# Filler matmuls on TensorE in the waiting spots of the MoE routing phase

A Trainium2 kernel in raw Bass, reviewed for correctness before it was run.

## The reference

~~~python
import math
import jax, jax.numpy as jnp
from jax import lax
import numpy as np
D_MODEL = 1024
BATCH = 1
SEQ = 256
DEPTH = 2
DN_ALPHA = (2 * DEPTH) ** 0.25
DN_BETA = (8 * DEPTH) ** -0.25
LN_EPS = 1e-5
CONV_WIDTH = D_MODEL // 2
CONV_GROUPS = 8
CONV_TAPS = 3
LRU_WIDTH = D_MODEL // 2
LRU_HEADS = 8
LRU_HEAD_DIM = LRU_WIDTH // LRU_HEADS
LRU_CONV_TAPS = 4
LRU_C = 8.0
L0_IN_COLS = 3 * CONV_WIDTH + 2 * LRU_WIDTH
N_HEADS = 16
HEAD_DIM = 64
N_KV_GROUPS = 4
HEADS_PER_GROUP = N_HEADS // N_KV_GROUPS
KV_WIDTH = N_KV_GROUPS * HEAD_DIM
CMP_STRIDE = 16
CMP_BLOCK = 2 * CMP_STRIDE
CMP_HIDDEN = 256
SEL_BLOCK = 64
N_SEL = 16
WINDOW = 512
Q_BLOCK = 128
ROPE_THETA = 10000.0
L1_IN_COLS = N_HEADS * HEAD_DIM + 6 * KV_WIDTH + 3 * N_HEADS
FORCE = 1e4
NEG = -1e30
TINY = 1e-30
N_GROUPS = 4
EXPERTS_PER_GROUP = 8
N_EXPERTS = N_GROUPS * EXPERTS_PER_GROUP
TOP_K = 2
EXPERT_FF = 512
MOE_BLOCK = 256
kernel_name = "hybrid_conv_rglru_nsa_hiermoe_deepnorm"
F32 = jnp.float32
def _layernorm(x, g, b):
    xf = x.astype(F32)
    mu = jnp.mean(xf, -1, keepdims=True)
    var = jnp.mean(jnp.square(xf - mu), -1, keepdims=True)
    y = (xf - mu) * lax.rsqrt(var + LN_EPS)
    return (y * g.astype(F32) + b.astype(F32)).astype(x.dtype)
def _causal_dwconv(x, w):
    taps, S = w.shape[0], x.shape[1]
    xp = jnp.pad(x, ((0, 0), (taps - 1, 0), (0, 0)))
    y = xp[:, 0:S] * w[0]
    for k in range(1, taps):
        y = y + xp[:, k:k + S] * w[k]
    return y
def _rglru(xc, w_a, b_a, w_x, b_x, lam):
    Bn, S, C = xc.shape
    xh = xc.reshape(Bn, S, LRU_HEADS, LRU_HEAD_DIM)
    r = jax.nn.sigmoid((jnp.einsum('bshi,hij->bshj', xh, w_a).reshape(Bn, S, C) + b_a).astype(F32))
    i = jax.nn.sigmoid((jnp.einsum('bshi,hij->bshj', xh, w_x).reshape(Bn, S, C) + b_x).astype(F32))
    log_a = -LRU_C * r * jax.nn.softplus(-lam.astype(F32))
    a = jnp.exp(log_a)
    mult = jnp.sqrt(jnp.maximum(-jnp.expm1(2.0 * log_a), 0.0))
    u = mult * i * xc.astype(F32)
    def comb(left, right):
        a1, b1 = left
        a2, b2 = right
        return a1 * a2, a2 * b1 + b2
    _, h = lax.associative_scan(comb, (a, u), axis=1)
    return h.astype(xc.dtype)
def _even_mixer(x, w_in, conv_w, lru_conv_w, lru_conv_b, w_a, b_a, w_x, b_x, lam, w_out):
    z = x @ w_in
    W = CONV_WIDTH
    bg, cg, hc, gate, xl = jnp.split(z, [W, 2 * W, 3 * W, 3 * W + LRU_WIDTH], axis=-1)
    y_conv = bg * _causal_dwconv(cg * hc, conv_w)
    xc = _causal_dwconv(xl, lru_conv_w) + lru_conv_b
    y_lru = _rglru(xc, w_a, b_a, w_x, b_x, lam) * jax.nn.gelu(gate)
    return jnp.concatenate([y_conv, y_lru], axis=-1) @ w_out
def _rope(x, cos, sin):
    xf = x.astype(F32)
    x1, x2 = jnp.split(xf, 2, axis=-1)
    c = cos[None, :, None, :]
    s = sin[None, :, None, :]
    return jnp.concatenate([x1 * c - x2 * s, x2 * c + x1 * s], axis=-1).astype(x.dtype)
def _masked_softmax(s, mask):
    s = jnp.where(mask, s, NEG)
    s = s - jnp.max(s, axis=-1, keepdims=True)
    p = jnp.exp(s) * mask
    return p / jnp.maximum(jnp.sum(p, axis=-1, keepdims=True), TINY)
def _compress(k, pe, w1, w2):
    Bn, S, G, dk = k.shape
    ch = k.reshape(Bn, S // CMP_STRIDE, CMP_STRIDE, G, dk)
    blocks = jnp.concatenate([ch[:, :-1], ch[:, 1:]], axis=2)
    blocks = blocks + pe[None, None, :, None, :]
    flat = blocks.transpose(0, 1, 3, 2, 4).reshape(Bn, blocks.shape[1], G, CMP_BLOCK * dk)
    return jax.nn.gelu(flat @ w1) @ w2
def _nsa_mixer(x, w_in, cmp_k_pe, cmp_k_w1, cmp_k_w2, cmp_v_pe, cmp_v_w1, cmp_v_w2, w_out):
    Bn, S, _ = x.shape
    G, R, dk = N_KV_GROUPS, HEADS_PER_GROUP, HEAD_DIM
    z = x @ w_in
    qd = N_HEADS * HEAD_DIM
    cuts = [qd + j * KV_WIDTH for j in range(7)]
    q, kc, vc, ks, vs, kw, vw, gl = jnp.split(z, cuts, axis=-1)
    q = q.reshape(Bn, S, N_HEADS, dk)
    kc, vc, ks, vs, kw, vw = [t.reshape(Bn, S, G, dk) for t in (kc, vc, ks, vs, kw, vw)]
    pos = jnp.arange(S, dtype=F32)
    inv = ROPE_THETA ** (-jnp.arange(0, dk, 2, dtype=F32) / dk)
    ang = pos[:, None] * inv[None, :]
    cos, sin = jnp.cos(ang), jnp.sin(ang)
    q = _rope(q, cos, sin)
    kc = _rope(kc, cos, sin)
    ks = _rope(ks, cos, sin)
    kw = _rope(kw, cos, sin)
    gates = jax.nn.sigmoid(gl.astype(F32)).reshape(Bn, S, G, R, 3)
    kcmp = _compress(kc, cmp_k_pe, cmp_k_w1, cmp_k_w2)
    vcmp = _compress(vc, cmp_v_pe, cmp_v_w1, cmp_v_w2)
    n_cmp = kcmp.shape[1]
    n_slc = S // SEL_BLOCK
    n_top = min(N_SEL, n_slc)
    ksb = ks.reshape(Bn, n_slc, SEL_BLOCK, G, dk).transpose(0, 3, 1, 2, 4)
    vsb = vs.reshape(Bn, n_slc, SEL_BLOCK, G, dk).transpose(0, 3, 1, 2, 4)
    kwp = jnp.pad(kw, ((0, 0), (WINDOW, 0), (0, 0), (0, 0)))
    vwp = jnp.pad(vw, ((0, 0), (WINDOW, 0), (0, 0), (0, 0)))
    c_start = jnp.arange(n_cmp) * CMP_STRIDE
    j_idx = jnp.arange(n_slc)
    j_start = j_idx * SEL_BLOCK
    overlap = ((c_start[:, None] < j_start[None, :] + SEL_BLOCK)
               & (c_start[:, None] + CMP_BLOCK > j_start[None, :])).astype(F32)
    scale = HEAD_DIM ** -0.5
    bidx = jnp.arange(Bn)[:, None, None, None]
    gidx = jnp.arange(G)[None, :, None, None]
    def block(qi):
        qs = qi * Q_BLOCK
        t = qs + jnp.arange(Q_BLOCK)
        qb = lax.dynamic_slice_in_dim(q, qs, Q_BLOCK, 1).reshape(Bn, Q_BLOCK, G, R, dk)
        gb = lax.dynamic_slice_in_dim(gates, qs, Q_BLOCK, 1)
        s_c = jnp.einsum('bqgrd,bcgd->bgrqc', qb, kcmp).astype(F32) * scale
        m_c = (c_start + CMP_BLOCK - 1)[None, :] <= t[:, None]
        p_c = _masked_softmax(s_c, m_c)
        o_c = jnp.einsum('bgrqc,bcgd->bqgrd', p_c.astype(x.dtype), vcmp)
        imp = jnp.einsum('bgrqc,cj->bgqj', p_c, overlap)
        bt = t // SEL_BLOCK
        forced = ((j_idx[None, :] == 0) | (j_idx[None, :] == bt[:, None])
                  | (j_idx[None, :] == bt[:, None] - 1))
        future = j_idx[None, :] > bt[:, None]
        imp = jnp.where(forced, FORCE, jnp.where(future, -FORCE, imp))
        _, sel = lax.top_k(imp, n_top)
        ksel = ksb[bidx, gidx, sel]
        vsel = vsb[bidx, gidx, sel]
        s_s = jnp.einsum('bqgrd,bgqnkd->bgrqnk', qb, ksel).astype(F32) * scale
        kpos = sel[..., None] * SEL_BLOCK + jnp.arange(SEL_BLOCK)
        m_s = (kpos <= t[None, None, :, None, None]).reshape(Bn, G, 1, Q_BLOCK, n_top * SEL_BLOCK)
        p_s = _masked_softmax(s_s.reshape(Bn, G, R, Q_BLOCK, n_top * SEL_BLOCK), m_s)
        p_s = p_s.reshape(Bn, G, R, Q_BLOCK, n_top, SEL_BLOCK).astype(x.dtype)
        o_s = jnp.einsum('bgrqnk,bgqnkd->bqgrd', p_s, vsel)
        kwb = lax.dynamic_slice_in_dim(kwp, qs, WINDOW + Q_BLOCK, 1)
        vwb = lax.dynamic_slice_in_dim(vwp, qs, WINDOW + Q_BLOCK, 1)
        wpos = qs - WINDOW + jnp.arange(WINDOW + Q_BLOCK)
        m_w = ((wpos[None, :] <= t[:, None]) & (wpos[None, :] > t[:, None] - WINDOW)
               & (wpos[None, :] >= 0))
        s_w = jnp.einsum('bqgrd,bkgd->bgrqk', qb, kwb).astype(F32) * scale
        p_w = _masked_softmax(s_w, m_w).astype(x.dtype)
        o_w = jnp.einsum('bgrqk,bkgd->bqgrd', p_w, vwb)
        o = gb[..., 0:1] * o_c + gb[..., 1:2] * o_s + gb[..., 2:3] * o_w
        return o.astype(x.dtype).reshape(Bn, Q_BLOCK, N_HEADS * dk)
    out = lax.map(block, jnp.arange(S // Q_BLOCK))
    out = out.transpose(1, 0, 2, 3).reshape(Bn, S, N_HEADS * dk)
    return out @ w_out
def _hier_moe(x, w_rg, b_rg, w_re, b_re, w_gate, w_up, w_down):
    Bn, S, D = x.shape
    T = Bn * S
    xf = x.reshape(T, D)
    tok_ar = jnp.arange(T)
    lg = (xf @ w_rg).astype(F32) + b_rg.astype(F32)
    pg = jax.nn.softmax(lg, axis=-1)
    g_star = jnp.argmax(lg, axis=-1)
    p_grp = pg[tok_ar, g_star][:, None]
    le = ((xf @ w_re).astype(F32) + b_re.astype(F32)).reshape(T, N_GROUPS, EXPERTS_PER_GROUP)
    pe = jax.nn.softmax(le[tok_ar, g_star], axis=-1)
    v, idx = lax.top_k(pe, TOP_K)
    w = p_grp * v / jnp.sum(v, axis=-1, keepdims=True)
    e = g_star[:, None] * EXPERTS_PER_GROUP + idx
    A = T * TOP_K
    e_flat = e.reshape(A)
    w_flat = w.reshape(A)
    tok = jnp.repeat(tok_ar, TOP_K)
    order = jnp.argsort(e_flat)
    e_s, tok_s, w_s = e_flat[order], tok[order], w_flat[order]
    counts = jnp.bincount(e_flat, length=N_EXPERTS)
    starts = jnp.cumsum(counts) - counts
    padded = (counts + MOE_BLOCK - 1) // MOE_BLOCK * MOE_BLOCK
    pad_end = jnp.cumsum(padded)
    pad_start = pad_end - padded
    dest = pad_start[e_s] + jnp.arange(A) - starts[e_s]
    n_blocks = -(-A // MOE_BLOCK) + N_EXPERTS
    P = n_blocks * MOE_BLOCK
    xs = jnp.zeros((P, D), x.dtype).at[dest].set(xf[tok_s])
    block_e = jnp.minimum(jnp.searchsorted(pad_end, jnp.arange(n_blocks) * MOE_BLOCK, side='right'),
                          N_EXPERTS - 1)
    def expert_block(args):
        xb, eb = args
        h = jax.nn.silu(xb @ w_gate[eb]) * (xb @ w_up[eb])
        return h @ w_down[eb]
    ys = lax.map(expert_block, (xs.reshape(n_blocks, MOE_BLOCK, D), block_e)).reshape(P, D)
    y = jnp.zeros((T, D), x.dtype).at[tok_s].add(ys[dest] * w_s[:, None].astype(x.dtype))
    return y.reshape(Bn, S, D)
def _moe_params(key, prefix):
    k = jax.random.split(key, 7)
    D = D_MODEL
    return {
        prefix + "router_group_w": jax.random.normal(k[0], (D, N_GROUPS), F32) * D ** -0.5,
        prefix + "router_group_b": jax.random.normal(k[1], (N_GROUPS,), F32) * 0.01,
        prefix + "router_expert_w": jax.random.normal(k[2], (D, N_EXPERTS), F32) * D ** -0.5,
        prefix + "router_expert_b": jax.random.normal(k[3], (N_EXPERTS,), F32) * 0.01,
        prefix + "expert_w_gate": jax.random.normal(k[4], (N_EXPERTS, D, EXPERT_FF), F32) * D ** -0.5,
        prefix + "expert_w_up": jax.random.normal(k[5], (N_EXPERTS, D, EXPERT_FF), F32) * D ** -0.5,
        prefix + "expert_w_down": jax.random.normal(k[6], (N_EXPERTS, EXPERT_FF, D), F32)
        * (EXPERT_FF ** -0.5 * DN_BETA),
    }
def _ln_params(key, prefix):
    k1, k2 = jax.random.split(key)
    return {prefix + "_g": 1.0 + 0.02 * jax.random.normal(k1, (D_MODEL,), F32),
            prefix + "_b": 0.02 * jax.random.normal(k2, (D_MODEL,), F32)}
def setup_inputs(seed: int = 0) -> dict:
    key = jax.random.key(seed)
    ks = jax.random.split(key, 32)
    D = D_MODEL
    p = {}
    p["x"] = jax.random.normal(ks[0], (BATCH, SEQ, D), F32)
    p["l0_w_in"] = jax.random.normal(ks[1], (D, L0_IN_COLS), F32) * D ** -0.5
    p["l0_conv_w"] = jax.random.normal(ks[2], (CONV_TAPS, CONV_WIDTH), F32) * CONV_TAPS ** -0.5
    p["l0_lru_conv_w"] = jax.random.normal(ks[3], (LRU_CONV_TAPS, LRU_WIDTH), F32) * LRU_CONV_TAPS ** -0.5
    p["l0_lru_conv_b"] = jax.random.normal(ks[4], (LRU_WIDTH,), F32) * 0.01
    p["l0_lru_w_a"] = jax.random.normal(ks[5], (LRU_HEADS, LRU_HEAD_DIM, LRU_HEAD_DIM), F32) * LRU_HEAD_DIM ** -0.5
    p["l0_lru_b_a"] = jax.random.normal(ks[6], (LRU_WIDTH,), F32) * 0.01
    p["l0_lru_w_x"] = jax.random.normal(ks[7], (LRU_HEADS, LRU_HEAD_DIM, LRU_HEAD_DIM), F32) * LRU_HEAD_DIM ** -0.5
    p["l0_lru_b_x"] = jax.random.normal(ks[8], (LRU_WIDTH,), F32) * 0.01
    u = jax.random.uniform(ks[9], (LRU_WIDTH,), F32, minval=0.9, maxval=0.999)
    a0 = u ** (1.0 / LRU_C)
    p["l0_lru_lambda"] = jnp.log(a0) - jnp.log1p(-a0)
    p["l0_w_out"] = jax.random.normal(ks[10], (CONV_WIDTH + LRU_WIDTH, D), F32) * (D ** -0.5 * DN_BETA)
    p.update(_ln_params(ks[11], "l0_ln1"))
    p.update(_moe_params(ks[12], "l0_"))
    p.update(_ln_params(ks[13], "l0_ln2"))
    ones_kv = jnp.ones((KV_WIDTH,), F32)
    beta_kv = jnp.full((KV_WIDTH,), DN_BETA, F32)
    col_scale = jnp.concatenate([jnp.ones((N_HEADS * HEAD_DIM,), F32), ones_kv, beta_kv, ones_kv, beta_kv,
                                 ones_kv, beta_kv, jnp.ones((3 * N_HEADS,), F32)])
    p["l1_w_in"] = jax.random.normal(ks[14], (D, L1_IN_COLS), F32) * (D ** -0.5) * col_scale[None, :]
    p["l1_cmp_k_pe"] = jax.random.normal(ks[15], (CMP_BLOCK, HEAD_DIM), F32) * 0.02
    p["l1_cmp_k_w1"] = jax.random.normal(ks[16], (CMP_BLOCK * HEAD_DIM, CMP_HIDDEN), F32) * (CMP_BLOCK * HEAD_DIM) ** -0.5
    p["l1_cmp_k_w2"] = jax.random.normal(ks[17], (CMP_HIDDEN, HEAD_DIM), F32) * CMP_HIDDEN ** -0.5
    p["l1_cmp_v_pe"] = jax.random.normal(ks[18], (CMP_BLOCK, HEAD_DIM), F32) * 0.02
    p["l1_cmp_v_w1"] = jax.random.normal(ks[19], (CMP_BLOCK * HEAD_DIM, CMP_HIDDEN), F32) * (CMP_BLOCK * HEAD_DIM) ** -0.5
    p["l1_cmp_v_w2"] = jax.random.normal(ks[20], (CMP_HIDDEN, HEAD_DIM), F32) * CMP_HIDDEN ** -0.5
    p["l1_w_out"] = jax.random.normal(ks[21], (N_HEADS * HEAD_DIM, D), F32) * (D ** -0.5 * DN_BETA)
    p.update(_ln_params(ks[22], "l1_ln1"))
    p.update(_moe_params(ks[23], "l1_"))
    p.update(_ln_params(ks[24], "l1_ln2"))
    return p
def reference(x,
              l0_w_in, l0_conv_w, l0_lru_conv_w, l0_lru_conv_b, l0_lru_w_a, l0_lru_b_a, l0_lru_w_x,
              l0_lru_b_x, l0_lru_lambda, l0_w_out, l0_ln1_g, l0_ln1_b,
              l0_router_group_w, l0_router_group_b, l0_router_expert_w, l0_router_expert_b,
              l0_expert_w_gate, l0_expert_w_up, l0_expert_w_down, l0_ln2_g, l0_ln2_b,
              l1_w_in, l1_cmp_k_pe, l1_cmp_k_w1, l1_cmp_k_w2, l1_cmp_v_pe, l1_cmp_v_w1, l1_cmp_v_w2,
              l1_w_out, l1_ln1_g, l1_ln1_b,
              l1_router_group_w, l1_router_group_b, l1_router_expert_w, l1_router_expert_b,
              l1_expert_w_gate, l1_expert_w_up, l1_expert_w_down, l1_ln2_g, l1_ln2_b):
    mixers = (
        lambda h: _even_mixer(h, l0_w_in, l0_conv_w, l0_lru_conv_w, l0_lru_conv_b, l0_lru_w_a, l0_lru_b_a,
                              l0_lru_w_x, l0_lru_b_x, l0_lru_lambda, l0_w_out),
        lambda h: _nsa_mixer(h, l1_w_in, l1_cmp_k_pe, l1_cmp_k_w1, l1_cmp_k_w2, l1_cmp_v_pe, l1_cmp_v_w1,
                             l1_cmp_v_w2, l1_w_out),
    )
    norms1 = ((l0_ln1_g, l0_ln1_b), (l1_ln1_g, l1_ln1_b))
    norms2 = ((l0_ln2_g, l0_ln2_b), (l1_ln2_g, l1_ln2_b))
    moes = ((l0_router_group_w, l0_router_group_b, l0_router_expert_w, l0_router_expert_b,
             l0_expert_w_gate, l0_expert_w_up, l0_expert_w_down),
            (l1_router_group_w, l1_router_group_b, l1_router_expert_w, l1_router_expert_b,
             l1_expert_w_gate, l1_expert_w_up, l1_expert_w_down))
    for layer in range(DEPTH):
        x = _layernorm(DN_ALPHA * x + mixers[layer](x), *norms1[layer])
        x = _layernorm(DN_ALPHA * x + _hier_moe(x, *moes[layer]), *norms2[layer])
    return x
_drawn_inputs = setup_inputs
def setup_inputs(seed=0):
    import zlib
    import numpy as np
    out = dict(_drawn_inputs(seed))
    spreads = {}
    factors = {'l0_lru_conv_b': 7.359,
     'l0_lru_b_a': 64.0,
     'l0_lru_b_x': 64.0,
     'l0_router_group_b': 8.0,
     'l0_router_expert_b': 25.598,
     'l1_cmp_k_pe': 31.119,
     'l1_cmp_k_w1': 5.682,
     'l1_cmp_k_w2': 4.39,
     'l1_cmp_v_pe': 23.327,
     'l1_router_group_b': 64.0,
     'l1_router_expert_b': 31.259,
     'l1_ln2_g': 8.158,
     'l1_ln2_b': 7.805,
     'l0_ln2_g': 2.708}
    for name, (base, spread) in spreads.items():
        noise = np.random.default_rng([zlib.crc32(name.encode()), seed]).standard_normal(out[name].shape)
        drawn = base * np.exp(spread * noise) if base else spread * noise
        out[name] = __import__('jax').numpy.asarray(drawn.astype(out[name].dtype))
    for name, factor in factors.items():
        out[name] = (out[name] * factor).astype(out[name].dtype)
    return out
~~~

## The kernel before

This version passed the check below.

Parts that the change does not touch are left out, as marked.

~~~python
import concourse.bass as bass
from concourse import mybir
from contextlib import ExitStack
SEQ, D, FF, NE, NG = 256, 1024, 512, 32, 4
CW = 512
KT = D // 128
NT = SEQ // 128
WIN = 64
NSLOT = 2 * SEQ
NPAD = NSLOT + WIN
NWIN = SEQ // WIN
ALPHA = (2 * 2) ** 0.25
LN_EPS = 1e-5
NH, DK, NKV = 16, 64, 4
NBLK = SEQ // 16 - 1
NB = NBLK + 1
SCALE = DK ** -0.5
TINY = 1e-30
RING = 9
GL = 48
L0_COLS = [4 * CW, 3 * CW, CW, 2 * CW, 0]
L0_UNITS = 7
L1_UNITS = 9
MIX_BASE = [0, L0_UNITS + 3 * NE]
EXP_BASE = [L0_UNITS, L0_UNITS + 3 * NE + L1_UNITS]
L1_COLS = [2, 3, 4, 0, 1]
C_ID, C_UP, C_ONE, C_CAUS, C_IOTA, C_EPS, C_ROW, C_ALPHA = 0, 128, 256, 384, 512, 1024, 1025, 1026
N_CONST = 1154
A_ROPE, A_CMPA, A_CMPM, A_OWN, N_ATT = 0, 128, 160, 192, 200
P_CONV, P_LCONV, P_LCB, P_BA, P_BX, P_LAM = 0, 12, 28, 32, 36, 40
N_PARAM = 44
def program(nc, a, out):
    f32, i32, u32 = mybir.dt.float32, mybir.dt.int32, mybir.dt.uint32
    ALU, ACT, AX = mybir.AluOpType, mybir.ActivationFunctionType, mybir.AxisListType
    ctx = ExitStack()
    with ctx:
        def sb(name, shape, dt=f32):
            return ctx.enter_context(nc.sbuf_tensor(name, shape, dt))
        def sem(name):
            return ctx.enter_context(nc.semaphore(name))
# ... lines 41 to 60 left out
        bank = [ctx.enter_context(nc.psum_tensor(f"bank{i}", [128, 512], f32)) for i in range(8)]
        def w_(lo, n, parts=128, p0=0):
            return work[p0:p0 + parts, lo:lo + n]
        ident, upper, ones = cst[:, C_ID:C_ID + 128], cst[:, C_UP:C_UP + 128], cst[:, C_ONE:C_ONE + 128]
        causal, iota = cst[:, C_CAUS:C_CAUS + 128], cst[:, C_IOTA:C_IOTA + 512]
        catt = w_(12320, N_ATT)
# ... lines 67 to 118 left out
        P = w_(10752, 1536).rearrange("p (n s) -> p n s", n=3)
# ... lines 120 to 122 left out
        GB = [2048, 9600]
        S = {n: sem(n) for n in (
# ... lines 125 to 137 left out
        UNITS = 24
# ... lines 139 to 143 left out
        BLOCK_END = [3, 7, 15, 23]
        PT = [ring[:, (MIX_BASE[1] + 5 + i) % RING, :] for i in range(2)]
        GATHER = [0, 1, 7, 2, 3, 0, 1, 7]
# ... lines 147 to 169 left out
        def _(sp):
# ... lines 171 to 175 left out
            def expert_srcs(L, e):
# ... lines 177 to 179 left out
                return [w[bass.ds(e, 1)].rearrange("o (k p) c -> p (o k) c", p=128) for w in (g, u, d)]
            sp.dma_start(ident, a["consts"][:, C_ID:C_ID + 128]).then_inc(S["ident_loaded"], 16)
            sp.dma_start(x_tok[:, :, :], a["x"][0].rearrange("(t p) d -> p t d", p=128)).then_inc(S["x_loaded"], 16)
            for L in range(2):
# ... lines 184 to 222 left out
                                             (S["pv_done"], 4) if m < 7 else (S["resid_ps"], 8 + m - 4)))
                        load(n, src)
                def expert_loads(e, r):
                    for k, src in enumerate(expert_srcs(L, e)):
                        used = ("gu_done", "gu_done", "down_done")[k]
                        sp.wait_ge(S[used], NE * L + e - 2)
                        load(EXP_BASE[L] + 3 * r + k, src)
                with sp.Fori(0, 9) as i:
                    for r in range(3):
                        e = sp.snap(i * 3 + 3 + r)
                        expert_loads(e, r)
                for e in (30, 31):
                    expert_loads(e, e % 3)
                sp.wait_ge(S["offs_ready"], L + 1)
                most = sp.value_load(mxi[0:1, 0:1], min_val=0, max_val=SEQ)
                with sp.If(most > WIN):
                    v = ovf[L]
                    sp.wait_ge(S["down_done"], NE * L + NE - 1)
                    def again(e):
                        srcs = expert_srcs(L, e)
                        if not (type(e) is int and e == 0):
                            sp.wait_ge(v["down"], e * (NWIN - 1))
                        for k, src in enumerate(srcs):
                            dst = ring[:, slot_of(EXP_BASE[L] + k), :].rearrange("p (k c) -> p k c", k=src.shape[1])
                            sp.dma_start(dst, src).then_inc(v[("gate_in", "up_in", "down_in")[k]], 16)
                    again(0)
                    with sp.Fori(1, NE) as e:
                        again(sp.snap(e + 0))
                    sp.wait_ge(v["down"], NE * (NWIN - 1))
            for t in range(NT):
                for h in range(2):
                    sp.wait_ge(S[("x_half", "x_ready")[h]], 6 + t + 1)
                    cs = slice(512 * h, 512 * h + 512)
                    sp.dma_start(out[0, 128 * t:128 * (t + 1), cs], x_tok[:, t, cs]).then_inc(S["out_done"], 16)
            sp.wait_ge(S["out_done"], 64)
        @block.gpsimd
        def _(pool):
            pool.memset(xl[:, :, 0:3], 0.0).then_inc(S["pads_zeroed"], 1)
            pool.memset(cghc[:, :, 0:2], 0.0).then_inc(S["pads_zeroed"], 1)
            def bcast(src, n):
                return src.rearrange("(o n) -> o n", o=1).to_broadcast([128, n])
            def load_gb(L, which):
                g, b = gb_view(L, which)
                k = f"l{L}_ln{which + 1}"
                pool.dma_start(g, bcast(a[k + "_g"], D)).then_inc(S[("gb1_loaded", "gb2_loaded")[which]], 16)
                pool.dma_start(b, bcast(a[k + "_b"], D)).then_inc(S[("gb1_loaded", "gb2_loaded")[which]], 16)
            for L in range(2):
                if L == 1:
                    pool.wait_ge(S["x_ready"], 4)
                    pool.dma_start(glw, a["l1_w_in"][:, 2560:2608].rearrange("(k p) c -> p k c", p=128)).then_inc(S["l1small_loaded"], 16)
                    for u in range(2):
                        pool.dma_start(w2k[:, :, 64 * u:64 * u + 64], a["l1_cmp_k_w2"].rearrange("(m p) c -> p m c", p=128)).then_inc(S["l1small_loaded"], 16)
                    pool.dma_start(w2v, a["l1_cmp_v_w2"].rearrange("(m p) c -> p m c", p=128)).then_inc(S["l1small_loaded"], 16)
                    pool.dma_start(pe_, a["pe"]).then_inc(S["l1small_loaded"], 16)
                    pool.dma_start(catt, a["att_consts"]).then_inc(S["l1small_loaded"], 16)
                    pool.wait_ge(S["ct_ps"], 4)
                    for n in range(2):
                        pool.memset(blk[n][:, :, :, NBLK], 0.0).then_inc(S["blk_zeroed"], 1)
                    pool.wait_ge(S["blk_ready"], 2)
                    pool.memset(kcbd, 0.0).then_inc(S["kc_zeroed"], 1)
                    pool.wait_ge(S["z1_done"], 10)
                    pool.wait_ge(S["kc_zeroed"], 1)
                    for u in range(2):
                        if u:
                            pool.wait_ge(S["kpad_zeroed"], 1)
                        pool.memset(kpad[64 - 64 * u:128 - 64 * u, :, u], 0.0).then_inc(S["kpad_zeroed"], 1)
                    pool.wait_ge(S["kpad_zeroed"], 2)
                    for n in range(UNITS):
                        k = 4 if n < 8 else 2
                        pool.wait_ge(S["rs_ready"], n + 1)
                        pv = P[:, n % 3, :].rearrange("p (k s) -> p k s", k=k)
                        pool.tensor_tensor(pv, pv, arec[:, n % 3, 0:k].unsqueeze(2).to_broadcast([128, k, 512 // k]),
                                           ALU.mult).then_inc(S["p_scaled"], 1)
                if L == 0:
                    pool.wait_ge(S["ylru_ready"], 4)
                else:
                    pool.wait_ge(S["qT_ps"], 4)
                    pool.wait_ge(S["sc_cmp"], 2)
                load_gb(L, 0)
                pool.dma_start(wr, a[f"wr{L}"].rearrange("(k p) n -> p k n", p=128)).then_inc(S["router_loaded"], 16)
                pool.dma_start(rbias[:, :], bcast(a[f"br{L}"], 36)).then_inc(S["rbias_loaded"], 16)
                pool.wait_ge(S["resid_ps"], 8 * L + 4)
                load_gb(L, 1)
                pool.wait_ge(S["x_ready"], 4 * L + 2)
                pool.wait_ge(S["router_ps"], L + 1)
                pool.memset(xsT[:, :, NSLOT:NPAD], 0.0).then_inc(S["pads_zeroed"], 1)
                for h in range(2):
                    pool.wait_ge(*((S["pads_zeroed"], 3 + L) if h == 0 else (S["sel_zeroed"], 2 * L + 1)))
                    pool.memset(sel[h][64 - 64 * h:128 - 64 * h, :], 0.0).then_inc(S["sel_zeroed"], 1)
                pool.wait_ge(S["gather_ps"], 10 * (L + 1))
                pool.wait_ge(S["gather_act"], 5 * (L + 1))
                pool.wait_ge(S["gather_dve"], 5 * (L + 1))
                pool.wait_ge(S["pads_zeroed"], 3 + L)
                pool.wait_ge(S["offs_ready"], L + 1)
                def window(i, s):
                    off = pool.value_load(offi[0:1, bass.ds(i, 1)], min_val=0, max_val=NSLOT)
                    return lambda: pool.tensor_copy(xw, xsT[:, :, bass.ds(off, WIN)]).then_inc(s, 1)
                window(1, S["xw_ready"])()
                with pool.Fori(2, NE) as e:
                    copy = window(e, S["xw_ready"])
                    pool.wait_ge(S["gu_done"], e + NE * L)
                    copy()
                pool.wait_ge(S["gu_done"], NE * (L + 1))
                most = pool.value_load(mxi[0:1, 0:1], min_val=0, max_val=SEQ)
                with pool.If(most > WIN):
                    with pool.Fori(0, NE) as e:
                        for w in range(1, NWIN):
                            window(e + NE * w, ovf[L]["xw"])()
                            pool.wait_ge(ovf[L]["gu"], e * (NWIN - 1) + w)
        @block.tensor
        def _(pe):
            mm, tr = nc.tensor.matmul, nc.tensor.transpose
            def unit(n, k=KT):
                pe.wait_ge(full[slot_of(n)], arrived(n))
                return ring[:, slot_of(n), :].rearrange("p (k c) -> p k c", k=k)
            def transpose_x(t, count):
                for hf in range(2):
                    pe.wait_ge(S[("x_half", "x_ready")[hf]], count)
                    for c in range(4):
                        last = tr(bank[4 + 2 * t + hf][:, 128 * c:128 * c + 128],
                                  x_tok[:, t, 512 * hf + 128 * c:512 * hf + 128 * c + 128], ident)
                    last.then_inc(S["xT_ps"], 1)
            def project_out(L, src, t, h, ks=range(KT)):
                w = unit(MIX_BASE[L] + (5 if L == 0 else 7) + h)
                for k in ks:
                    last = mm(resid(2 * L, t, h), src[t][:, k, :], w[:, k, :], start=(k == 0), stop=(k == KT - 1))
                if ks[-1] == KT - 1:
                    last.then_inc(S["resid_ps"], 1)
            def mixer0():
                pe.wait_ge(S["x_loaded"], 16)
                for t in range(NT):
                    for hf in range(2):
                        for c in range(4):
                            last = tr(bank[2 * t + hf][:, 128 * c:128 * c + 128],
                                      x_tok[:, t, 512 * hf + 128 * c:512 * hf + 128 * c + 128], ident)
                        last.then_inc(S["x0T_ps"], 1)
                pe.wait_ge(S["unit0_half"], 16)
                pe.wait_ge(S["x0T_act"], 2)
                for k in range(KT):
                    if k == 4:
                        pe.wait_ge(S["x0T_dve"], 2)
                        w = unit(0)
                    else:
                        w = ring[:, 0, :].rearrange("p (k c) -> p k c", k=KT)
                    for m in range(4):
                        last = mm(bank[4 + m][:, 0:256], w[:, k, 128 * m:128 * m + 128], xT0[:, k, :], start=(k == 0), stop=(k == KT - 1))
                        if k == KT - 1 and m % 2:
                            last.then_inc(S["z0_done"], 1)
                for u in range(1, 5):
                    w = unit(u)
                    if u >= 3:
                        pe.wait_ge(S["z0_act"], 2 * (u - 1))
                    for m in range(4):
                        for k in range(KT):
                            last = mm(bank[2 * (u % 2) + m // 2][:, 256 * (m % 2):256 * (m % 2) + 256],
                                      w[:, k, 128 * m:128 * m + 128], xT0[:, k, :], start=(k == 0), stop=(k == KT - 1))
                        if m % 2:
                            last.then_inc(S["z0_done"], 1)
                    if u == 1:
                        pe.wait_ge(S["wbd_loaded"], 16)
                        pe.wait_ge(S["xc_ready"], 4)
                        for g in range(8):
                            last = mm(bank[4 + g // 2][:, 256 * (g % 2):256 * (g % 2) + 256], wbd[:, g, :], xc[:, g % 4, :],
                                      start=True, stop=True)
                            if g % 2:
                                last.then_inc(S["gate_ps"], 1)
                pe.wait_ge(S["ylru_ready"], 4)
                pe.wait_ge(S["z0_dve"], 4)
                for t in range(NT):
                    for h in range(2):
                        if t and h:
                            transpose_x(0, 1)
                        project_out(0, [yT[:, :, 128 * u:128 * u + 128] for u in range(NT)], t, h)
            def mixer1():
                for t in range(NT):
                    transpose_x(t, 3 + t)
                pe.wait_ge(S["xT_evac"], 4 * 2)
                def project_in(c, t):
                    w = unit(MIX_BASE[1] + c)
                    if c >= 2:
                        pe.wait_ge(S["z1_evac"], 2 * (c - 2) + t + 1)
                    for k in range(KT):
                        last = mm(bank[2 * (c % 2) + t][:, :], xT1[:, k, 128 * t:128 * t + 128], w[:, k, :],
                                  start=(k == 0), stop=(k == KT - 1))
                    last.then_inc(S["z1_done"], 1)
                def turn_c(n):
                    for t in range(NT):
                        if n == 0:
                            pe.wait_ge(S["kdup_done"], t + 1)
                            pe.wait_ge(S["z1_evac"], t + 1)
                        else:
                            pe.wait_ge(S["ct_evac"], t + 1)
                        for g in range(NKV):
                            last = tr(bank[5 + t][:, 128 * g:128 * g + 128], kd[:, n, t].rearrange("p g u d -> p g (u d)")[:, g, :], ident)
                        last.then_inc(S["ct_ps"], 1)
                def turn_q(t, x, b):
                    for j in range(4):
                        last = tr(bank[b][:, 128 * j:128 * j + 128], qz[:, t, x, j].rearrange("p u d -> p (u d)"), ident)
                    last.then_inc(S["qT_ps"], 1)
                project_in(0, 0)
                project_in(0, 1)
                project_in(1, 0)
                project_in(1, 1)
                pe.wait_ge(S["l1small_loaded"], 96)
                for k in range(KT):
                    last = mm(bank[4][0:GL, 0:SEQ], glw[:, k, :], xT1[:, k, :], start=(k == 0), stop=(k == KT - 1))
                last.then_inc(S["gl_done"], 1)
                turn_c(0)
                project_in(2, 0)
                pe.wait_ge(S["gT_ready"], 1)
                for t in range(NT):
                    last = tr(bank[4][:, 256 + 64 * t:256 + 64 * t + GL], gT[:, 128 * t:128 * t + 128], ident[0:GL, 0:GL])
                last.then_inc(S["gl_done"], 1)
                project_in(2, 1)
                turn_c(1)
                project_in(3, 0)
                project_in(3, 1)
                for b in range(2):
                    pe.wait_ge(S["ct_evac"], 4)
                    pe.wait_ge(S["z1_rope"], 4 + 2 * b)
                    for x in range(2):
                        for t in range(NT):
                            last = tr(bank[5 + b][:, 256 * x + 128 * t:256 * x + 128 * t + 128], krot[:, b, t, x], ident)
                    last.then_inc(S["kT_ps"], 1)
                project_in(4, 0)
                project_in(4, 1)
                w1 = [unit(MIX_BASE[1] + 5 + n, 16) for n in range(2)]
                pe.wait_ge(S["blk_ready"], 2)
                for k in range(16):
                    for n in range(2):
                        last = mm(bank[7][64 * n:64 * n + 64, 0:256], blk[n][:, k].rearrange("p g b -> p (g b)"), w1[n][:, k, :],
                                  start=(k == 0), stop=(k == 15))
                last.then_inc(S["cmp1_done"], 1)
                for t in range(NT):
                    pe.wait_ge(S["z1_rope"], 7 + t)
                    turn_q(t, 0, 2 + t)
                pe.wait_ge(S["cmp1_gelu"], 1)
                for m in range(2):
                    last = tr(bank[7][:, 256 + 128 * m:384 + 128 * m], hc[:, 128 * m:128 * m + 128], ident)
                last.then_inc(S["hc_ps"], 1)
                def compress():
                    pe.wait_ge(S["hc_evac"], 3)
                    pe.wait_ge(S["kpad_ready"], 2)
                    for m in range(2):
                        mm(bank[5][:, 0:64], w2k[:, m, :], hk[:, m, :], start=(m == 0), stop=(m == 1))
                    for x in range(2):
                        for m in range(2):
                            last = mm(bank[5][:, 64 + 64 * x:128 + 64 * x], hx[:, m, x, :], w2v[:, m, :], start=(m == 0), stop=(m == 1))
                    last.then_inc(S["cmp2_done"], 1)
                def scores(n):
                    t, x, j, us = unit_of(n)
                    N = 512 // len(us)
                    if n == 0:
                        pe.wait_ge(S["z1_evac"], 10)
                        pe.wait_ge(S["kpad_ready"], 4)
                        pe.wait_ge(S["qT_evac"], 2)
                    if n == 4:
                        pe.wait_ge(S["qT_evac"], 4)
                    if n >= 3:
                        pe.wait_ge(S["p_exp"], n - 2)
                    for i, u in enumerate(us):
                        last = mm(bank[n % 3][:, N * i:N * i + N], qT[:, t, x, j], kpad[:, x, u, :, 0:128 * (t + 1)], start=True, stop=True)
                    last.then_inc(S["sc_done"], 1)
                def turn(n):
                    if n >= 2:
                        pe.wait_ge(S["pt_evac"], n - 1)
                    if n < 2:
                        pe.wait_ge(S["qT_evac"], 4)
                    pe.wait_ge(S["p_scaled"], n + 1)
                    for i in range(4):
                        last = tr(bank[3 + n % 2][:, 128 * i:128 * i + 128], P[:, n % 3, 128 * i:128 * i + 128], ident)
                    last.then_inc(S["pt_ps"], 1)
                def values(B):
                    t, x = B // 2, B % 2
                    pe.wait_ge(S["pt_evac"], BLOCK_END[B] + 1)
                    if B == 0:
                        pe.wait_ge(S["vbd_ready"], 2)
                        pe.wait_ge(S["kc_evac"], 2)
                    if B >= 2:
                        pe.wait_ge(S["o_evac"], B - 1)
                    ob = bank[5 + x]
                    if t == 0:
                        pt = PT[x][:, 0:2048].rearrange("p (j u b q) -> p u b j q", j=4, u=2, b=2)
                    else:
                        pt = PT[x].rearrange("p (j u b q) -> p u b j q", j=4, u=2, b=4)
                    parts = 2 * (t + 1)
                    def add(i, first=False, end=False):
                        for u in range(2):
                            last = mm(ob[64 * u:64 * u + 64, :], vv[:, i % (t + 1), i // (t + 1), 2 * x + u, :], pt[:, u, i],
                                      start=first, stop=end)
                        return last
                    for i in range(parts - 1):
                        add(i, first=(i == 0))
                    if B == 0:
                        pe.wait_ge(S["pcT_evac"], 1)
                    for j in range(4):
                        for u in range(2):
                            mm(ob[64 * u:64 * u + 64, 128 * j:128 * j + 128], vbd[:, x, 2 * j + u, :], pcT[:, t, x, :], start=False, stop=False)
                    add(parts - 1, end=True).then_inc(S["pv_done"], 1)
                scores(0)
                scores(1)
                scores(2)
                compress()
                for t in range(NT):
                    pe.wait_ge(S["z1_rope"], 9 + t)
                    if t == 0:
                        pe.wait_ge(S["gl_evac"], 4)
                    else:
                        pe.wait_ge(S["qT_evac"], 2)
                    turn_q(t, 1, 4 - t)
                def scores_c(t):
                    pe.wait_ge(S["qT_evac"], 3 + t)
                    pe.wait_ge(S["kc_evac"], 2)
                    for x in range(2):
                        for j in range(4):
                            lo = 32 * (8 * t + 4 * x + j)
                            last = mm(bank[7][:, lo:lo + 32], qT[:, t, x, j], kcbd[:, x].rearrange("p u c -> p (u c)"), start=True, stop=True)
                    last.then_inc(S["sc_cmp"], 1)
                for n in range(UNITS):
                    if n + 3 < UNITS:
                        scores(n + 3)
                    if n == 0:
                        scores_c(0)
                    turn(n)
                    if n == 1:
                        scores_c(1)
                    if n == 4:
                        pe.wait_ge(S["pc_ready"], 1)
                        for t in range(NT):
                            for x in range(2):
                                last = tr(bank[7][:, 256 * t + 128 * x:256 * t + 128 * x + 128],
                                          pc[:, t, 8 * x:8 * x + 8].rearrange("p h c -> p (h c)"), ident)
                        last.then_inc(S["pcT_ps"], 1)
                    if n == 5:
                        values(0)
                    if n > 5 and n - 1 in BLOCK_END:
                        values(BLOCK_END.index(n - 1))
                    if n >= UNITS - 4:
                        pe.wait_ge(S["o_evac"], 2)
                        m = n - (UNITS - 4)
                        project_out(1, oT, 0, 0, range(2 * m, 2 * m + 2))
                values(3)
                project_out(1, oT, 0, 1)
                pe.wait_ge(S["o_evac"], 4)
                project_out(1, oT, 1, 0)
                transpose_x(0, 5)
                project_out(1, oT, 1, 1)
            def moe(L):
                for t in range(NT):
                    if t:
                        transpose_x(t, 4 * L + t + 1)
                    pe.wait_ge(S["router_loaded"], 16 * (L + 1))
                    pe.wait_ge(S["xT_evac"], 4 * (2 * L) + 2 * t + 2)
                    for k in range(KT):
                        last = mm(bank[0][:, 64 * t:64 * t + 36], moe_xT[:, k, 128 * t:128 * t + 128], wr[:, k, :],
                                  start=(k == 0), stop=(k == KT - 1))
                last.then_inc(S["router_ps"], 1)
                am = rt[:, 256:320].rearrange("p (t e) -> p t e", t=NT)
                pe.wait_ge(S["assign_ready"], L + 1)
                mm(bank[1][:, 0:64], upper, am.rearrange("p t e -> p (t e)"), start=True, stop=False)
                mm(bank[1][:, 32:64], ones, am[:, 0, :], start=False, stop=True)
                mm(bank[1][:, 64:96], ones, am[:, 0, :], start=True, stop=False)
                mm(bank[1][:, 64:96], ones, am[:, 1, :], start=False, stop=True).then_inc(S["pos_ps"], 1)
                pe.wait_ge(S["pick_ready"], 2 * L + 1)
                for c in range(KT):
                    for t in range(NT):
                        last = mm(bank[2 + c // 4][:, 128 * (c % 4):128 * (c % 4) + 128], x_tok[:, t, 128 * c:128 * c + 128],
                                  pick[:, t, 0:128], start=(t == 0), stop=(t == NT - 1))
                    if c % 4 == 3:
                        last.then_inc(S["gather_ps"], 1)
                def gather(c):
                    for t in range(NT):
                        last = mm(bank[GATHER[c]][:, 0:384], x_tok[:, t, 128 * c:128 * c + 128], pick[:, t, 128:512],
                                  start=(t == 0), stop=(t == NT - 1))
                    last.then_inc(S["gather_ps"], 1)
                pe.wait_ge(S["pick_ready"], 2 * L + 2)
                gather(0)
                gather(1)
                def gate_up(wg, wu, s, window=xw):
                    for k in range(KT):
                        mm(bank[4][0:64, :], window[:, k, :], wg[:, k, :], start=(k == 0), stop=(k == KT - 1))
                        last = mm(bank[4][64:128, :], window[:, k, :], wu[:, k, :], start=(k == 0), stop=(k == KT - 1))
                    last.then_inc(s, 1)
                def turn(s):
                    for c in range(4):
                        last = tr(bank[5][:, 128 * c:128 * c + 128], gu[:, 128 * c:128 * c + 128], ident)
                    last.then_inc(s, 1)
                def down(wd, hin, s):
                    for k in range(4):
                        mm(bank[6][0:64, :], hin[:, k, :], wd[:, k, 0:512], start=(k == 0), stop=(k == 3))
                        last = mm(bank[6][64:128, :], hin[:, k, :], wd[:, k, 512:1024], start=(k == 0), stop=(k == 3))
                    last.then_inc(s, 1)
                def scatter(s, end=False, extra=False):
                    for t in range(NT):
                        for h in range(2):
                            last = mm(bank[2 * t + h][:, :], sel[h][:, 128 * t:128 * t + 128], yw, start=False, stop=end,
                                      skip_group_check=extra)
                            if end:
                                last.then_inc(S["resid_ps"], 1)
                    if not end:
                        last.then_inc(s, 1)
                def arrive(n0, i, k):
                    pe.wait_ge(full[slot_of(n0)], i * 16 + arrived(n0))
                    return ring[:, slot_of(n0), :].rearrange("p (k c) -> p k c", k=k)
                def expert_in(e, r, i):
                    pe.wait_ge(S["xw_ready"], e + (NE - 1) * L)
                    wg, wu = [arrive(EXP_BASE[L] + 3 * r + k, i, KT) for k in range(2)]
                    gate_up(wg, wu, S["gu_done"])
                def expert_turn(e):
                    pe.wait_ge(S["gu_evac"], e + (NE * L + 1))
                    turn(S["turn_done"])
                def expert_down(e, r, i):
                    pe.wait_ge(S["h_ready"], e + (NE * L + 1))
                    down(arrive(EXP_BASE[L] + 3 * r + 2, i, 4), hT, S["down_done"])
                def expert_out(e, end=False):
                    pe.wait_ge(S["y_evac"], e + (NE * L + 1))
                    pe.wait_ge(S["sel_ready"], e + (NE * L + 1))
                    scatter(S["sc_out"], end)
                pe.wait_ge(S["gather_act"], 5 * L + 1)
                pe.wait_ge(S["gather_dve"], 5 * L + 1)
                gate_up(arrive(EXP_BASE[L], 0, KT), arrive(EXP_BASE[L] + 1, 0, KT), S["gu_done"], xsT[:, :, 0:WIN])
                gather(2)
                gather(3)
                expert_turn(0)
                gather(4)
                pe.wait_ge(S["gather_act"], 5 * L + 2)
                gather(5)
                expert_down(0, 0, 0)
                pe.wait_ge(S["gather_dve"], 5 * L + 2)
                gather(6)
                pe.wait_ge(S["gather_act"], 5 * L + 3)
                gather(7)
                pe.wait_ge(S["gather_dve"], 5 * L + 3)
                pe.wait_ge(S["gather_act"], 5 * L + 4)
                for n in range(2):
                    for c in range(2):
                        for t in range(NT):
                            last = mm(bank[2 + n][:, 256 * c + 128 * t:256 * c + 128 * t + 128],
                                      slotw[:, n, c, t:t + 1].to_broadcast([128, 128]), ident, start=True, stop=True)
                    last.then_inc(S["rows_ps"], 1)
                def alpha_x(t):
                    for h in range(2):
                        mm(bank[2 * t + h][:, :], alpha, x_tok[:, t, 512 * h:512 * h + 512], start=True, stop=False)
                pe.wait_ge(S["gather_dve"], 5 * L + 4)
                pe.wait_ge(S["gather_act"], 5 * (L + 1))
                alpha_x(0)
                expert_in(1, 1, 0)
                expert_turn(1)
                pe.wait_ge(S["rows_evac"], 2 * (L + 1))
                alpha_x(1)
                expert_down(1, 1, 0)
                expert_in(2, 2, 0)
                expert_out(0)
                expert_turn(2)
                expert_out(1)
                with pe.Fori(0, 9) as i:
                    for r in range(3, 6):
                        expert_in(i * 3 + r, r, i)
                        expert_down(i * 3 + (r - 1), r - 1, i)
                        expert_turn(i * 3 + r)
                        expert_out(i * 3 + (r - 1))
                expert_in(30, 30, 0)
                expert_down(29, 29, 0)
                expert_turn(30)
                expert_out(29)
                expert_down(30, 30, 0)
                expert_in(31, 31, 0)
                expert_turn(31)
                expert_out(30)
                pe.wait_ge(S["h_ready"], NE * (L + 1))
                most = pe.value_load(mxi[0:1, 0:1], min_val=0, max_val=SEQ)
                with pe.If(most > WIN):
                    v = ovf[L]
                    wg, wu = [ring[:, slot_of(EXP_BASE[L] + k), :].rearrange("p (k c) -> p k c", k=KT) for k in range(2)]
                    wd = ring[:, slot_of(EXP_BASE[L] + 2), :].rearrange("p (k c) -> p k c", k=4)
                    with pe.Fori(0, NE) as e:
                        for n in ("gate_in", "up_in", "down_in"):
                            pe.wait_ge(v[n], e * 16 + 16)
                        for w in range(1, NWIN):
# ... lines 702 to 709 left out
                            pe.wait_ge(v["sel"], 2 * c)
                            scatter(v["out"], extra=True)
                expert_down(31, 31, 0)
                expert_out(31, end=True)
            pe.wait_ge(S["ident_loaded"], 16)
            mixer0()
# ... lines 716 to 720 left out
        def _(act):
# ... lines 722 to 769 left out
            def mixer1():
# ... lines 771 to 832 left out
                def exps(n):
                    k = 4 if n < 8 else 2
                    W = 512 // k
# ... lines 836 to 944 left out
        def _(dve):
# ... lines 946 to 1191 left out
            def moe(L):
# ... lines 1193 to 1334 left out
                with dve.Fori(1, NE - 1) as e:
                    expert(e)
                expert(NE - 1, last=True)
                most = dve.value_load(mxi[0:1, 0:1], min_val=0, max_val=SEQ)
                with dve.If(most > WIN):
# ... lines 1340 to 1386 left out
def kernel(**inputs):
# ... lines 1388 to 1417 left out
    aps = {k: nc.dram_tensor("in_" + k, v.shape, mybir.dt.from_np(v.dtype), kind="ExternalInput").ap()
           for k, v in arrays.items()}
    out = nc.dram_tensor("out", (1, SEQ, D), mybir.dt.float32, kind="ExternalOutput").ap()
# ... lines 1421 to 1424 left out
~~~

## The change

While the router of each MoE layer waits on LayerNorm, top-k and the assignment arithmetic, TensorE sits idle and its clock gate can drop it to half rate. The change adds a helper, `keep_clock(n)`, that issues `n` identity-by-identity matmuls into a scratch part of PSUM bank 6. It is called before the second token tile's transpose, after the router matmuls and after the position matmuls. The gather and expert matmuls that follow should then start on a warm array, with no result changed.

~~~diff
--- before.py
+++ after.py
@@ -334,8 +334,11 @@
             mm, tr = nc.tensor.matmul, nc.tensor.transpose
             def unit(n, k=KT):
                 pe.wait_ge(full[slot_of(n)], arrived(n))
                 return ring[:, slot_of(n), :].rearrange("p (k c) -> p k c", k=k)
+            def keep_clock(n):
+                for _ in range(n):
+                    mm(bank[6][:, 0:128], ident, ident, start=True, stop=True)
             def transpose_x(t, count):
                 for hf in range(2):
                     pe.wait_ge(S[("x_half", "x_ready")[hf]], count)
                     for c in range(4):
@@ -569,21 +572,24 @@
                 project_out(1, oT, 1, 1)
             def moe(L):
                 for t in range(NT):
                     if t:
+                        keep_clock(10)
                         transpose_x(t, 4 * L + t + 1)
                     pe.wait_ge(S["router_loaded"], 16 * (L + 1))
                     pe.wait_ge(S["xT_evac"], 4 * (2 * L) + 2 * t + 2)
                     for k in range(KT):
                         last = mm(bank[0][:, 64 * t:64 * t + 36], moe_xT[:, k, 128 * t:128 * t + 128], wr[:, k, :],
                                   start=(k == 0), stop=(k == KT - 1))
                 last.then_inc(S["router_ps"], 1)
+                keep_clock(16)
                 am = rt[:, 256:320].rearrange("p (t e) -> p t e", t=NT)
                 pe.wait_ge(S["assign_ready"], L + 1)
                 mm(bank[1][:, 0:64], upper, am.rearrange("p t e -> p (t e)"), start=True, stop=False)
                 mm(bank[1][:, 32:64], ones, am[:, 0, :], start=False, stop=True)
                 mm(bank[1][:, 64:96], ones, am[:, 0, :], start=True, stop=False)
                 mm(bank[1][:, 64:96], ones, am[:, 1, :], start=False, stop=True).then_inc(S["pos_ps"], 1)
+                keep_clock(12)
                 pe.wait_ge(S["pick_ready"], 2 * L + 1)
                 for c in range(KT):
                     for t in range(NT):
                         last = mm(bank[2 + c // 4][:, 128 * (c % 4):128 * (c % 4) + 128], x_tok[:, t, 128 * c:128 * c + 128],
~~~

## The check

The check is the build for the chip, then a run in the instruction-level simulator with its race detector on. The run must end, and the outputs must be finite and agree with the reference within bounds. The ways it can end:

A. it passes
B. a data race: two accesses to the same memory (SBUF, PSUM or DRAM) that nothing orders, a PSUM bank conflict among them
C. a semaphore race: a wait that different increments can meet, or an increment or clear that is not ordered with a wait and can change what the wait sees
D. deadlock or hang: instructions wait on each other for ever, whether the build finds the cycle, the simulator stops, or the run times out
E. NaN or inf turns up in an output or on the way
F. wrong values: finite, but they differ from the reference by more than the check allows
G. a read of memory that was never written or still holds another tile's data, or an access out of bounds
H. the build refuses the kernel: no space, an operand or instruction that the hardware rules do not allow, or a check of the builder such as low-precision accumulation
I. the chip stops the program with an error

## The review, before the run

The new instructions read `ident` and write `bank[6][:, 0:128]`. They wait on nothing and increment nothing, so no semaphore count moves. The question is who holds bank 6 at each of the three sites, in both layers.

**Operand.** `ident` is loaded once, and PE passes `pe.wait_ge(S["ident_loaded"], 16)` before `mixer0()`. Every existing transpose reads it, including those in `moe(1)`. The matmul is 128x128 fp32 with 128 output columns in one bank, which is legal.

**Site 1, `keep_clock(10)` before `transpose_x(1, ...)`.** This is the riskiest site. The old first write of bank 6 here came after the `x_half` wait, and the filler now runs ahead of it. Older readers of bank 6 must therefore be ordered by earlier PE waits.
- Layer 0: bank 6 last held gate products `g = 4, 5` from `bank[4 + g // 2]`. Their consumers feed `ylru_ready`, and PE waits `S["ylru_ready"], 4` before any `project_out`. The older unit-0 result in bank 6 was covered by `xc_ready` 4.
- Layer 1: bank 6 last held `values(1)` and `values(3)` through `ob = bank[5 + x]`. PE waits `S["o_evac"], 4` before `project_out(1, oT, 1, 0)`, so all four blocks are out.
- The t=0 transposes use `bank[4 + 2 * t + hf]`, banks 4 and 5. The t=0 router uses bank 0.

What remains is `resid(2 * L, 1, h)`, which LayerNorm may still be reading. Its definition is not shown, so its banks must be inferred.
- The MoE residual is `bank[2 * t + h]`, by `alpha_x` and `scatter`.
- In layer 1, tile (0,0) is accumulated from n = 20. Banks 0 to 2 hold scores, 3 and 4 transposes, and 5 last held `values(2)`, which the `o_evac` 2 wait does not cover, while `values(3)` will overwrite 6. It is likely bank 7.
- Tile (0,1) follows `values(3)` with no wait on its evacuation, so it cannot be bank 6.
- For the other tiles, `2 * t + h` gives 1, 2 and 3. All are free by then: `turn(23)` waits `p_scaled` 24 and `values(3)` waits `pt_evac` 24.
- That layout also fits the t=0 router writing bank 0 while t=1 is being normalised.

Bank 6 for a t=1 residual is not strictly excluded. If it were used, the filler would overwrite the sum under a DVE or ACT read. This inference deserves the least trust.

**Site 2, `keep_clock(16)` after `router_ps`.** Bank 6 now holds tile 1's transpose, hf = 0. PE has already waited `xT_evac >= 4 * (2 * L) + 2 * t + 2`, which is 4 in layer 0 and 12 in layer 1. Four evacuations each for `moe(0)`, `mixer1` and `moe(1)` make 4, 8 and 12. The wait needs every evacuation so far, including bank 6. Safe.

**Site 3, `keep_clock(12)` after `pos_ps`.** Positions are in bank 1, the picked gathers go to banks 2 and 3, and later gathers use `GATHER`, which lists 0, 1, 2, 3 and 7. Nothing reads bank 6 until `down` for expert 0. Safe.

**PE against PE.** The fillers, the transpose and `down` write bank 6 in program order on one engine. The Trainium skill's TensorE page says matmuls start and complete in order, so a later increment on `xT_ps` or `down_done` also covers the fillers.

**Accumulation state.** The PSUM page of the Trainium skill says a start matmul clears written-bits over the whole bank and quadrants. No group is open in bank 6 at any site: `values` closes with `end=True`, and `down` starts at `k == 0`. Open groups in other banks are untouched. The position group in bank 1 closes before site 3.

**Values and hang.** The filler output is a finite identity that nothing reads. It adds 38 small matmuls per layer outside the hardware loops, and no wait that could block.

Chances: A 0.88, B 0.06, C 0.005, D 0.005, E 0.005, F 0.02, G 0.005, H 0.015, I 0.005.

Forecast: A

## The result

The version passed the check.

## An earlier try

An earlier version of this change failed with a data race:

~~~text
PsumBankConflict: PSUM bank conflict (core 0): DVE READ(bank3) and the earlier PE WRITE(bank3) both use PSUM bank 3, partitions 0-31, and nothing orders them: the earlier instruction is PE instruction #234 and engine DVE is only synchronized with PE instructions through #224. Two engines may not access one 2048-byte PSUM bank within the same 32-partition quadrant at the same time, reads included and whether or not their bytes overlap (here partitions 0-127 on PE and 0-127 on DVE): the bank is one single-ported RAM per partition and the hardware does not arbitrate. On trn2 the NEFF runs to completion and NRT reports TRAINIUM_NC_ERROR_TYPE_PSUM_COLLISION (NRT_EXEC_COMPLETED_WITH_ERR, code 1004), a colliding read can return corrupted data and a colliding Activation or DVE write is mostly dropped; measured for every pairing of a PE write, an Activation read or write and a DVE read or write in one block, clean across quadrants and across banks. Order the two with a semaphore wait, or put them on different banks. (neuron-cc's scheduler fences such pairs, in a pass concourse does not run; Tile serializes the accesses to each PSUM bank.)
[cut]
~~~

From that version to this one:

~~~diff
--- before.py
+++ after.py
@@ -331,19 +331,19 @@
                             pool.wait_ge(ovf[L]["gu"], e * (NWIN - 1) + w)
         @block.tensor
         def _(pe):
             mm, tr = nc.tensor.matmul, nc.tensor.transpose
             def unit(n, k=KT):
                 pe.wait_ge(full[slot_of(n)], arrived(n))
                 return ring[:, slot_of(n), :].rearrange("p (k c) -> p k c", k=k)
             def keep_clock(n):
                 for _ in range(n):
-                    mm(bank[3][:, 0:128], ident, ident, start=True, stop=True)
+                    mm(bank[6][:, 0:128], ident, ident, start=True, stop=True)
             def transpose_x(t, count):
                 for hf in range(2):
                     pe.wait_ge(S[("x_half", "x_ready")[hf]], count)
                     for c in range(4):
                         last = tr(bank[4 + 2 * t + hf][:, 128 * c:128 * c + 128],
                                   x_tok[:, t, 512 * hf + 128 * c:512 * hf + 128 * c + 128], ident)
                     last.then_inc(S["xT_ps"], 1)
             def project_out(L, src, t, h, ks=range(KT)):
                 w = unit(MIX_BASE[L] + (5 if L == 0 else 7) + h)
~~~

## Which parts matter

Each of these was run through the same check:

- the change without its part at lines 573 to 573 (from `transpose_x(t, 4 * L + t + 1)`) of the kernel before: passed the check
- the change without its part at lines 580 to 580 (from `am = rt[:, 256:320].rearrange("p (t e) -> p t e", t=NT)`) of the kernel before: passed the check

## Why

**Site 1, `keep_clock(10)` before the second tile's `transpose_x`, is where the earlier try's bank clashed, on the count below.** The fillers have no wait of their own. They run once the t=0 router matmuls have issued, while tile 1 may still be in LayerNorm. The old first write of bank 6 there came after the `x_half` wait; the new one comes before it.

The earlier try shows what the wrong bank does. With `bank[3][:, 0:128]` as target, the check reported "DVE READ(bank3) and the earlier PE WRITE(bank3)", with DVE synchronized only "through #224" and the write at "#234".

Counting only layer 0's matmuls and transposes gives:
- 16 input transposes, 32 for unit 0, 128 for units 1 to 4 and 8 gate products;
- 32 in `project_out` and 8 in `transpose_x(0, 1)`.

The total is 224. If numbering starts at 1 and skips waits, #224 is the last matmul of `project_out` for t=1, h=1, which carries `last.then_inc(S["resid_ps"], 1)`. The t=0 router is then #225 to #232, and #234 is the second filler of site 1. The numbering rule is not shown, but the match is exact. On this count, and with the inferred layout `2 * t + h`, DVE was reading the t=1, h=1 residual from bank 3. A start matmul there would also overwrite columns 0 to 127 of that sum.

Bank 6 has no such reader at that point.
- **Layer 0:** its last contents are gate products, from `bank[4 + g // 2]` with g = 4 and 5. PE has passed `pe.wait_ge(S["ylru_ready"], 4)`. That the gate readers precede that increment is inferred, since those lines are left out.
- **Layer 1:** its last contents are `values(3)`, from `ob = bank[5 + x]`. PE has passed `pe.wait_ge(S["o_evac"], 4)` before `project_out(1, oT, 1, 0)`.

**Site 2, `keep_clock(16)` after `router_ps`.** Bank 6 holds tile 1's first-half transpose, since 4 + 2 * 1 + 0 = 6. The wait `pe.wait_ge(S["xT_evac"], 4 * (2 * L) + 2 * t + 2)` asks for 4 in layer 0 and 12 in layer 1, every evacuation so far. Moved above that wait, the fillers would overwrite a transpose that may not have been read yet (not run).

**Site 3, `keep_clock(12)` after `pos_ps`.** Positions are in bank 1, and the next matmuls write banks 2 and 3. `GATHER = [0, 1, 7, 2, 3, 0, 1, 7]` omits 6. The next user of bank 6 is `down` for expert 0, on the same engine, opening with `start=(k == 0)`.

**Counts and values.** The fillers carry no wait and no `then_inc`, so every semaphore total is unchanged. Their result is a finite identity that nothing reads.

**What the runs settle.** The full change passed. So did the change without site 1 and the change without site 2, so neither is needed for a correct result. Leaving out site 3 was not run.

**What they do not settle.** `resid`'s definition is left out. On the count above, the failure points to one residual half in layer 0; layer 1's layout remains inferred, though the clean run shows no conflict on bank 6. Whether bank 3 would also have clashed at another site or in layer 1 is not shown. No timing is shown, so the benefit of the fillers is open.

## On a chip

The TensorE page of the Trainium skill describes the clock gate as a free-running window of about 3.4 µs, so whether 10, 16 and 12 fillers bridge the real waits depends on durations that no run above shows. If a filler outlasts a wait, it delays the matmuls behind it. That is a question of speed; the ordering argument rests on the semaphores in the code.

## The review in hindsight

The review was right. Its deciding step was to see that the filler at site 1 runs ahead of the `x_half` wait, and then to ask which earlier waits already cover bank 6's readers: `ylru_ready` 4 in layer 0 and `o_evac` 4 in layer 1.

It named the t=1 residual, still under LayerNorm, as the one reader that could clash, and inferred banks 2 and 3 for it. The earlier try bears this out for one half: DVE was caught reading bank 3, and by the instruction count its last synchronization with PE was the end of `project_out` for t=1, h=1.

Leaving a small chance on a bank 6 residual was fair, since the definition of `resid` is left out and nothing printed excludes it outright. No real flaw stands out.

## What to carry to other kernels

A filler matmul whose result is discarded is still a PSUM write, so at each place it is issued its bank must, in the quadrants it touches, be free of unordered reads and writes by other engines and of an open accumulation group, and the columns it writes must be free of data that is still needed. When filler is put in front of an existing wait, it loses that wait's protection: list the readers and writers that wait used to cover and find an earlier wait for each. The normalisation of a residual is such a reader, and in the earlier try the check reported the conflict on a bank that, by the instruction count, held one. Disjoint columns would not have helped, because a collision is judged by bank and 32-partition quadrant.
